# A change to a kernel

A Trainium2 kernel in Tile. Each change is traced through the code before it is run; then its result is given, and at the end why.

## The inputs

From the reference program:

~~~python
D_MODEL = 1024
BATCH = 1
SEQ = 256
DEPTH = 1
HEAD_DIM = 64
N_HEADS_A = 8
N_KV_A = 2
GQA_GROUP = N_HEADS_A // N_KV_A
N_HEADS_B = 8
WIDTH_A = N_HEADS_A * HEAD_DIM
WIDTH_B = N_HEADS_B * HEAD_DIM
KV_WIDTH_A = N_KV_A * HEAD_DIM
IN_WIDTH = WIDTH_A + 2 * KV_WIDTH_A + 3 * WIDTH_B
D_FF = 2816
CONV_WIDTH = 3
GRID_W = 64
ROPE_THETA = 10000.0
ROPE_AXIS_DIM = HEAD_DIM // 2
Q_BLOCK = 128
DIL_BLOCK = 64
DILATED_PATTERNS = ((128, 1), (512, 4), (2048, 16))
NORM_EPS = 1e-6
NEG_INF = -1e30
DEPTH_2 = 2
CTX_LEN = 256
ATT_HEADS = 8
ATT_HEAD_DIM = 64
ATT_QK_DIM = ATT_HEADS * 2 * ATT_HEAD_DIM
ATT_V_DIM = ATT_HEADS * 2 * ATT_HEAD_DIM
ROPE_BASE = 10000.0
ROPE_PAIRS = ATT_HEAD_DIM // 4
SSD_D_INNER = 2 * D_MODEL
SSD_HEAD_DIM = 64
SSD_HEADS = SSD_D_INNER // SSD_HEAD_DIM
SSD_GROUPS = 8
SSD_STATE = 128
SSD_CONV = 5
SSD_CHUNK = 128
SSD_CONV_DIM = SSD_D_INNER + 2 * SSD_GROUPS * SSD_STATE
D_FF_2 = 4 * D_MODEL
N_BRANCH = 2
N_MOD = 6
_drawn_inputs = setup_inputs
def setup_inputs(seed=0):
    out = dict(first_inputs(seed))
    for name, value in second_inputs(seed + 1).items():
        if name != "x":
            out[name + "_2"] = value
    return out
def setup_inputs(seed=0):
    import zlib
    import numpy as np
    out = dict(_drawn_inputs(seed))
    spreads = {}
    factors = {'conv_b': 4.52,
     'norm_mix_g_2': 4.553,
     'conv_b_2': 8.0,
     'ssd_d_2': 8.0,
     'ssd_norm_g_2': 7.683,
     'lambda_q1_2': 4.79,
     'lambda_k1_2': 8.0,
     'lambda_q2_2': 8.0,
     'lambda_k2_2': 8.0,
     'attn_subln_g_2': 8.0}
    for name, (base, spread) in spreads.items():
        noise = np.random.default_rng([zlib.crc32(name.encode()), seed]).standard_normal(out[name].shape)
        drawn = base * np.exp(spread * noise) if base else spread * noise
        out[name] = __import__('jax').numpy.asarray(drawn.astype(out[name].dtype))
    for name, factor in factors.items():
        out[name] = (out[name] * factor).astype(out[name].dtype)
    return out
~~~

## The kernel

This version passes the check below. Parts that the changes do not touch are left out, as marked.

~~~python
import math
from contextlib import ExitStack
from itertools import islice
import numpy as np
import concourse.bacc as bacc
import concourse.bass as bass
import concourse.tile as tile
from concourse import mybir
from concourse.bass_utils import run_bass_kernel_spmd
F32 = mybir.dt.float32
F32R = mybir.dt.float32r
I32 = mybir.dt.int32
# ... lines 13 to 18 left out
P = 128
# ... lines 20 to 51 left out
ROPE1 = np.arange(64).reshape(2, 2, 16).transpose(1, 0, 2).reshape(-1)
SOON = 250
CUTS = [slice(a, b) for a, b in ((0, 2), (2, 4), (4, 6), (6, 8))]
NWARM = 12
NEED_ROWS = 3
B1_STEP = [7] * 12 + [2.8] * 6
# ... lines 58 to 65 stand in the diff
    ([("ga", 0), ("ga", 1), ("ga", 2), ("ga", 3), ("gs", 0)],
     [[("ao", 0)], [("ao", 1)], [("ao", 2)], [("ao", 3)], [("gs", 1)], [], [("gs", 2)], [("gs", 3)]]),
)
class Stream:
    def __init__(self, gen, carry=False):
        self.gen, self.credit, self.carry = gen, 0, carry
    def run(self, columns):
        self.credit = columns + (self.credit if self.carry else 0)
        while self.credit > 0:
            n = next(self.gen, None)
            if n is None:
                break
            self.credit -= n
class Build:
# ... lines 80 to 82 left out
    def pool(self, name, bufs=1, space=None, reuse=None, side=None):
        kw = {} if side is None else {"side": side}
        if space is not None:
# ... lines 86 to 91 left out
        raw = self.wraw.tile([P, 8, 256], F32, tag="raw", name="raw")
# ... lines 93 to 112 left out
        raw = self.wraw.tile([P, 8, 256], F32, tag="raw", name="raw")
        nc.sync.dma_start(raw, src)
        hi = pool.tile([P, 8, 256], F32R, tag="whB", name="whB", bufs=bufs)
# ... lines 116 to 129 left out
    def mm2_g(self, outs, w, x, tok, k0=0, start=True, stop=True):
        kw = dict(skip_group_check=True)
        for k in range(8):
            xh, xl = x[0](k0 + k, tok), x[1](k0 + k, tok)
            for m in range(2):
                whi, wlo = w[m]
                self.mmul(outs[m], whi[:, k, :], xh, stop=False,
                          start=start and k == 0 and (m == 0 or outs[0].tensor is not outs[1].tensor), **kw)
# ... lines 138 to 140 left out
    def mm2(self, *args, **kw):
        for _ in self.mm2_g(*args, **kw):
            pass
    def mmA(self, *args, **kw):
        for _ in self.mmA_g(*args, **kw):
            pass
    def mmH_g(self, out, w, m, x, segs, **kw):
        for t in segs:
            yield from self.mmA_g(out[:, t], w, m, x, t, **kw)
    def mmH(self, *args, **kw):
        for _ in self.mmH_g(*args, **kw):
# ... lines 152 to 162 left out
    def mmB(self, *args, **kw):
        for _ in self.mmB_g(*args, **kw):
# ... lines 165 to 169 left out
    def soon(self):
        return self.tc.high_priority(offset=SOON)
# ... lines 172 to 180 left out
        for _ in range(3):
# ... lines 182 to 199 left out
        ps = self.psA.tile([P, 512], F32, tag="A", name="psw")
        for _ in range(n):
            self.mmul(ps[:, :P], self.one1, self.one1, start=True, stop=True)
    def rstd(self, accs, n, dim, pool, between=None, root=True):
# ... lines 204 to 230 left out
        pr = self.psC.tile([P, 512], F32, tag="C", name="psr")
# ... lines 232 to 251 left out
        self.wraw = es.enter_context(self.pool("wraw", 3))
        self.hp = es.enter_context(self.pool("hp"))
        self.dr = es.enter_context(self.pool("dr", space=DRAM))
        self.mm = es.enter_context(self.pool("mm", 3, space=PSUM))
        self.psA = es.enter_context(self.pool("psA", 2, space=PSUM))
        self.psB = es.enter_context(self.pool("psB", 1, space=PSUM))
        self.psC = es.enter_context(self.pool("psC", 1, space=PSUM))
        self.psD = es.enter_context(self.pool("psD", 1, space=PSUM))
# ... lines 260 to 292 left out
        for _ in self.ada_g(l, j, pool, (self.psD, "D")):
# ... lines 294 to 297 left out
        raw = pool.tile([P, 8, 256], F32, tag="araw", name="araw", bufs=2)
        self.nc.sync.dma_start(raw, self.a["ada"][l, i])
        return raw
    def ada_g(self, l, j, pool, psum, pend=None, raws=()):
        nc = self.nc
        raws = list(raws)
        ps = psum[0].tile([P, 512], F32, tag=psum[1], name="psada")
        for i in range(2):
            raw = raws.pop(0) if raws else self.ada_load1(l, 2 * j + i, pool)
            for kk in range(2):
                for q in range(4):
                    self.mmul(ps[32 * q:32 * q + 32, i * 256:(i + 1) * 256], self.cs[:, 2 * q + kk, :],
                                     raw[:, 2 * q + kk, :], start=kk == 0, stop=kk == 1,
                                     skip_group_check=True)
                yield 1024
        sb = pool.tile([P, 512], F32, tag="adasb", name="adasb")
        nc.scalar.copy(sb, ps)
        def later():
            pt = psum[0].tile([P, 512], F32, tag=psum[1], name="psadat")
            for i in range(4):
                self.transpose(pt[:, i * 128:(i + 1) * 128], sb[:, i * 128:(i + 1) * 128])
            m = self.mod[l][:, 4 * j:4 * j + 4, :]
            nc.vector.tensor_reduce(
                out=m, in_=pt.rearrange("p (t q r) -> p t r q", t=4, q=4)[:, :, 0:2, :], axis=AX.X, op=ADD)
            nc.vector.tensor_tensor(out=m, in0=m, in1=blast(self.vec(f"adab{l}", 4 * j, 4), 2), op=ADD)
        if pend is None:
            later()
        else:
            pend.append(later)
    def modcoef(self, l, which, g, col):
        nc = self.nc
        t = self.cp.tile([P, 8], F32, tag=f"A{which}{col}", name="Acoef")
# ... lines 330 to 332 left out
    def block1(self, xl, xc):
        nc, a = self.nc, self.a
        S = 256
        tk = slice(0, S)
        self.pin = True
        with ExitStack() as es:
            wk = es.enter_context(self.pool("b1", reuse="tile", side="right"))
            wf = es.enter_context(self.pool("wf", side="right"))
            ea = es.enter_context(ExitStack())
            wa = ea.enter_context(self.pool("b1a", reuse="tile"))
# ... lines 343 to 345 left out
            raw = self.wraw.tile([P, 8, 256], F32, tag="raw", name="raw")
            wkv = [wf.tile([P, 8, 256], F32R, tag=n, name=n, bufs=2) for n in ("whB", "wlB")]
# ... lines 348 to 350 left out
            acc = wa.tile([P, S], F32, name="sqa")
            pw = self.psC.tile([P, 512], F32, tag="C", name="psw")
            for _ in range(NWARM):
                self.mmul(pw[:, :P], self.one1, self.one1, start=True, stop=True)
            pskv = self.mm.tile([P, 512], F32, tag="mm", name="pskv")
            with self.tc.manual_schedule(engines={ENG.DVE, ENG.Activation}):
                for ks in CUTS:
# ... lines 358 to 363 left out
                    for t in range(2):
                        for _ in self.mmB_g(pskv[:, t * 256:(t + 1) * 256], wkv, hx, slice(t * 128, (t + 1) * 128),
                                            range(ks.start, ks.stop), t == 0):
                            pass
                for k in range(8):
                    if k == 0:
                        nc.scalar.activation(out=acc, in_=xl[:, k, :], func=AF.Square)
                    else:
                        sq = wa.tile([P, S], F32, tag="sq", name="sq", bufs=4)
# ... lines 373 to 376 left out
            rp = wa.tile([P, 256], F32, name="rp")
# ... lines 378 to 380 left out
            for nm, g in (("q", "qag"), ("k", "kag")):
                gc = wa.tile([P, 2, 64], F32, name="gc" + nm)
                gs = wa.tile([P, 2, 64], F32, name="gs" + nm)
# ... lines 384 to 391 left out
            qT = {nm: wa.tile([P, n, S], F32, name="T" + nm) for nm, n in (("qa", 4), ("qb", 4))}
            kT = {"ka": [wa.tile([P, 2, S], F32, name=f"Tka{i}") for i in range(2)], "kb": [xc[:, 4 * i:4 * i + 4, :] for i in range(2)]}
# ... lines 394 to 397 left out
            vA = wa.tile([P, 2, 128], F32, name="vA")
            vB = wa.tile([P, 2, 512], F32, name="vB")
            sq8 = wa.tile([P, 2, 8], F32, name="sq8")
            pend = []
            def flush():
                while pend:
                    pend.pop(0)()
# ... lines 405 to 409 left out
            def hstat(ps, n):
                sq = wa.tile([P, 2, 4, 64], F32, tag="hsq", name="hsq", bufs=2)[:, :, :n]
                nc.scalar.activation(out=sq, in_=ps, func=AF.Square)
                ms = wa.tile([P, 2, n], F32, tag=f"hms{n}", name="hms", bufs=2)
                nc.vector.tensor_reduce(out=ms, in_=sq, axis=AX.X, op=ADD)
                nc.vector.scalar_tensor_tensor(out=ms, in0=ms, scalar=1.0 / 64, in1=blast(rve, n), op0=MUL, op1=ADD)
                return self.rsqrt(ms.rearrange("p t h -> p (t h)"), wa, 2 * n, tag=f"hn{n}").rearrange("p (t h) -> p t h", t=2)
            def rope(ps, n, tab):
                gc, gs = tab
                y = wa.tile([P, 2, 4, 64], F32, tag="hy", name="hy", bufs=2)[:, :, :n]
                nc.vector.tensor_tensor(out=y, in0=ps, in1=b4(gc, n), op=MUL)
                y2 = wa.tile([P, 2, 4, 64], F32, tag="hy2", name="hy2")[:, :, :n]
                for x in range(2):
                    nc.vector.tensor_tensor(out=y2[:, :, :, 32 * x:32 * x + 32], in0=ps[:, :, :, 32 - 32 * x:64 - 32 * x],
                                            in1=b4(gs[:, :, 32 * x:32 * x + 32], n), op=MUL)
                nc.vector.tensor_tensor(out=y, in0=y, in1=y2, op=ADD)
                return y
            def products(ci):
                w = self.wloadB(a["w_in"][ci], wf, 2) if ci != 7 else w1
# ... lines 429 to 435 stand in the diff
            def turn4(y, dsts, scale=None):
                pt = self.mm.tile([P, 512], F32, tag="mm", name="ptq")
                for i in range(2):
                    for t in range(2):
                        self.transpose(pt[:, i * 256 + t * 128:i * 256 + t * 128 + 128], y[:, t, i * 128:(i + 1) * 128])
                p3 = pt.rearrange("p (i t) -> p i t", i=2)
                for rows, dst in dsts:
                    if scale is None:
# ... lines 444 to 447 left out
            def qk_g(ci, nm, q):
                ps = yield from products(ci)
                ps = ps.rearrange("p (t h d) -> p t h d", t=2, h=4)
                with self.soon():
                    y = qk_norm(ps, nm, q)
                def later():
                    js = slice(2 * q, 2 * q + 2)
                    dsts = [(slice(0, P), qT[nm][:, js, :])] if nm in qT else [(hrow[i], kT[nm][i][:, js, :]) for i in range(2)]
                    with self.soon():
                        turn4(y.rearrange("p t h d -> p t (h d)"), dsts, None if nm == "qa" else self.v1(nm + "c"))
                    ready.add((nm, q))
                pend.append(later)
            def qk_norm(ps, nm, q):
# ... lines 461 to 464 left out
                else:
                    if nm == "qb":
                        nc.vector.tensor_scalar(out=rs, in0=rs, scalar1=0.125, scalar2=None, op0=MUL)
                    y = wa.tile([P, 2, 4, 64], F32, tag="hy", name="hy", bufs=2)
                    nc.vector.tensor_tensor(out=y, in0=ps, in1=h64(rs), op=MUL)
                return y
            def v_g(ci, q):
                ps = yield from products(ci)
# ... lines 473 to 475 left out
                ready.add(("vb", q))
            def kv():
                p3 = pskv.rearrange("p (t c) -> p t c", t=2)
                for t in range(2):
                    nc.scalar.activation(out=vA[:, t, :], in_=p3[:, t, 128:], func=AF.Identity, scale=rt[:, t:t + 1])
# ... lines 481 to 487 stand in the diff
            mix = {"a": [wk.tile([P, 4, S], F32R, name="m" + n) for n in ("hi", "lo")]}
            sm, o, ss = {}, {}, {}
            for grp in "ab":
                sm[grp] = wk.tile([P, 2, 8], F32, name="sm" + grp)
                o[grp] = wk.tile([P, 2, 8, 64], F32, tag="o", name="o" + grp, bufs=2)
                ss[grp] = wk.tile([P, 2, 2], F32, name="ss" + grp)
            po = {}
            def scores(grp, h):
                j, i = h // 2, h % 2
                q_, k_ = (qT["qa"][:, j, :], kT["ka"][i][:, h // 4, :]) if grp == "a" else (qT["qb"][:, j, :], kT["kb"][i][:, j, :])
                ps = self.psA.tile([P, 512], F32, tag="A", name="pss")
                s3 = ps.rearrange("p (t k) -> p t k", t=2)
                for t in range(2):
                    self.mmul(s3[:, t, :], q_[:, t * 128:(t + 1) * 128], k_, start=True, stop=True)
                pr = wa.tile([P, 2, 256], F32, tag="pr", name="pr", bufs=3)
                mx = wa.tile([P, 2], F32, tag="mx", name="mx", bufs=3)
                if grp == "a":
                    nc.vector.tensor_reduce(out=mx, in_=s3, axis=AX.X, op=MAX, negate=True)
                    nc.vector.tensor_tensor(out=mx, in0=mx, in1=sq8[:, :, h], op=MUL)
                    src, sc = s3, [sq8[:, t, h:h + 1] for t in range(2)]
                else:
                    bt = wa.tile([P, 2, 256], F32, tag="bt", name="bt", bufs=2)
                    nc.sync.dma_start(bt, a["alibi"][h])
                    nc.vector.tensor_tensor(out=pr, in0=s3, in1=bt, op=ADD)
                    nc.vector.tensor_reduce(out=mx, in_=pr, axis=AX.X, op=MAX, negate=True)
                    src, sc = pr, [1.0, 1.0]
                for t in range(2):
                    nc.scalar.activation(out=pr[:, t, :], in_=src[:, t, :], func=AF.Exp, scale=sc[t],
                                         bias=mx[:, t:t + 1], accum_out=sm[grp][:, t, h:h + 1])
                return pr
            def turn(pr):
                pt = self.psB.tile([P, 512], F32, tag="B", name="ptp")
                for kt in range(2):
                    for t in range(2):
                        self.transpose(pt[:, kt * 256 + t * 128:kt * 256 + t * 128 + 128], pr[:, t, kt * 128:(kt + 1) * 128])
                pT = wa.tile([P, 2, 256], F32, tag="pT", name="pT", bufs=2)
                nc.scalar.copy(pT, pt.rearrange("p (a b) -> p a b", a=2))
                return pT
            def weigh(grp, h, pT):
                q, hh = h // 4, h % 4
                if hh == 0:
                    po[grp, q] = (self.psC if q == 0 else self.psD).tile([P, 512], F32, tag="CD"[q], name="po")
                ps = po[grp, q]
                for t in range(2):
                    for kt in range(2):
                        v = vA[:, kt, q * 64:(q + 1) * 64] if grp == "a" else vB[:, kt, h * 64:(h + 1) * 64]
                        self.mmul(ps[:, t * 256 + hh * 64:t * 256 + hh * 64 + 64], pT[:, kt, t * 128:(t + 1) * 128], v,
                                  start=kt == 0, stop=kt == 1, skip_group_check=True)
                if hh == 3:
                    hs = slice(4 * q, 4 * q + 4)
                    s = sm[grp][:, :, hs]
                    nc.vector.reciprocal(out=s, in_=s)
                    nc.vector.tensor_tensor(out=o[grp][:, :, hs], in0=ps.rearrange("p (t h d) -> p t h d", t=2, h=4), in1=h64(s), op=MUL)
                    for t in range(2):
                        junk = wk.tile([P, 256], F32, tag="junk", name="junk")
                        nc.scalar.activation(out=junk, in_=o[grp][:, t, hs].rearrange("p h d -> p (h d)"), func=AF.Square,
                                             accum_out=ss[grp][:, t, q:q + 1])
                if h == 7:
                    v = wk.tile([P, 2], F32, name="mv" + grp)
                    nc.vector.tensor_tensor(out=v, in0=ss[grp][:, :, 0], in1=ss[grp][:, :, 1], op=ADD)
                    nc.vector.tensor_scalar(out=v, in0=v, scalar1=1.0 / 512, scalar2=EPS, op0=MUL, op1=ADD)
                    r = self.rsqrt(v, wk, 2, tag="mr" + grp)
                    og = wk.tile([P, 512], F32, tag="og", name="og")
                    nc.sync.dma_start(og, a["oab"]["ab".index(grp)])
                    for t in range(2):
                        v = o[grp][:, t].rearrange("p h d -> p (h d)")
                        nc.vector.scalar_tensor_tensor(out=v, in0=v, scalar=r[:, t:t + 1], in1=og, op0=MUL, op1=MUL)
            def mixed(grp, parts=range(2)):
                if grp == "b":
# ... lines 557 to 563 stand in the diff
                                           o[grp][:, t].rearrange("p h d -> p (h d)")[:, (2 * i + m) * 128:(2 * i + m + 1) * 128])
                    ins = self.split(mhi[:, 2 * i:2 * i + 2], mlo[:, 2 * i:2 * i + 2], pt.rearrange("p (m t) -> p m t", m=2))
                return ins
            wo, pso = {}, {}
            def wout_g(c, half):
                if half == 0:
                    w = self.wloadB(a["w_out"][c], wf, 2)
                    wo[c] = [[v[:, :, m * 128:(m + 1) * 128] for v in w] for m in range(2)]
                    pso[c] = self.mm.tile([P, 512], F32, tag="mm", name="psx")
                for m in range(2):
                    for k in range(4 * half, 4 * half + 4):
                        whi, wlo = wo[c][m]
                        out = pso[c][:, m * 256:(m + 1) * 256]
                        xh, xl_ = [v[:, k - 4 * half, :S] for v in mix["ab"[half]]]
                        self.mmul(out, whi[:, k, :], xh, start=k == 0 and m == 0, stop=False, skip_group_check=True)
                        self.mmul(out, whi[:, k, :], xl_, start=False, stop=False, skip_group_check=True)
                        self.mmul(out, wlo[:, k, :], xh, start=False, stop=k == 7, skip_group_check=True)
                        yield 768
            def stream():
                ad = (n for j in range(NADA) for n in self.ada_g(0, j, wk, (self.mm, "mm"), pend))
                yield from v_g(7, 0)
                yield from qk_g(0, "qa", 0)
                for job in ((qk_g, 1, "qa", 1), (qk_g, 3, "qb", 0), (qk_g, 5, "kb", 0), (qk_g, 4, "qb", 1), (qk_g, 6, "kb", 1), (v_g, 8, 1)):
                    yield from job[0](*job[1:])
# ... lines 588 to 595 stand in the diff
            bg.run(13 * 768)
            pn = self.psC.tile([P, 512], F32, tag="C", name="pst")
            for t in range(2):
                self.mmul(pn[:, t:t + 1], acc[:, t * 128:(t + 1) * 128], self.one1[:, :1], start=True, stop=True,
                          skip_group_check=True)
            rv = wa.tile([P, 2], F32, name="rv")
            nc.vector.tensor_scalar(out=rv, in0=pn[:, :2], scalar1=1.0 / 1024, scalar2=EPS, op0=MUL, op1=ADD)
            rve = wa.tile([P, 2], F32, name="rve")
            nc.vector.tensor_scalar(out=rve, in0=rv, scalar1=EPS, scalar2=None, op0=MUL)
            with self.soon():
                rt = self.rsqrt(rv, wa, 2, tag="rt")
                kv()
            self.ada_start(wk)
            units = [(g, h) for g in "ab" for h in range(8)]
            need = {("a", 0): [("qa", 0)], ("a", 4): [("qa", 1)], ("b", 0): [("qb", 0), ("kb", 0)], ("b", 4): [("qb", 1), ("kb", 1)]}
            n, prs, pts = len(units), {}, {}
            for i in range(n + 2):
                step = B1_STEP[i] * 256
                if i < n:
                    while not all(v in ready for v in need.get(units[i], [])):
                        bg.run(256)
                    if units[i] in need:
                        bg.credit = 0
                        bg.run(NEED_ROWS * 768)
                        bg.credit = 0
                    with self.soon():
                        prs[i] = scores(*units[i])
                bg.run(step)
                if i > 1:
                    grp, h = units[i - 2]
                    while grp == "b" and ("vb", h // 4) not in ready:
                        bg.run(256)
                    with self.soon():
                        weigh(grp, h, pts.pop(i - 2))
                bg.run(step)
# ... lines 631 to 642 stand in the diff
            with self.soon():
                ins = mixed("b")
            with self.tc.issue_after(ins):
                w2 = self.wload(a["w_out"][2])
            mx = [lambda k, t, i=i: mix["ab"[k // 4]][i][:, k % 4, t] for i in range(2)]
            ew = self.es.enter_context(ExitStack())
            wq = ew.enter_context(self.pool("sq2", reuse="tile"))
            sq_ = wq.tile([P, 2, S], F32, name="sqs")
            for c in range(4):
                if c < 2:
                    for _ in wout_g(c, 1):
# ... lines 654 to 659 left out
                else:
                    ps = self.mm.tile([P, 512], F32, tag="mm", name="psx")
                    for m in range(2):
                        if c == 3 and m == 1:
                            ps1 = self.mm.tile([P, 512], F32, tag="mm", name="psx")
# ... lines 665 to 690 left out
            pu = [self.mm.tile([P, 512], F32, tag="mm", name="psu") for _ in range(2)]
# ... lines 692 to 701 left out
        with ExitStack() as es:
# ... lines 703 to 717 left out
            pend = []
            ghi = wk.tile([P, 22, S], F32R, name="ghi")
            glo = wk.tile([P, 22, S], F32R, name="glo")
            for m in range(22):
                ys = []
                if m > 1:
                    w = self.wload(a["w_up"][m], after=after if m == 3 else ())
                    ps = self.mm.tile([P, 512], F32, tag="mm", name="psu")
                    us = [ps[:, i * 256:(i + 1) * 256] for i in range(2)]
                    if m == 2:
                        self.mm2(us, w, hx, tk)
                    else:
                        for i in range(2):
                            self.mmA(us[i], w, i, hx, tk)
                else:
                    us = [wk.tile([P, S], F32, tag=f"cy{i}", name="cu", bufs=4) for i in range(2)]
                    with self.tc.issue_after(after[1]):
                        for i in range(2):
                            nc.vector.tensor_tensor(out=us[i], in0=pu[m][:, i * 256:(i + 1) * 256], in1=rs, op=MUL)
                for i, u in enumerate(us):
                    ci = 2 * m + i
                    y = wk.tile([P, S], F32, tag=f"cy{i}", name="cy", bufs=4)
                    nc.scalar.activation(out=y, in_=u, func=AF.Identity, scale=self.v1("cw", 44 + ci, 1),
                                         bias=self.v1("cb", ci, 1))
                    nc.vector.scalar_tensor_tensor(out=y[:, 1:], in0=u[:, :S - 1], scalar=self.v1("cw", ci, 1),
                                                   in1=y[:, 1:], op0=MUL, op1=ADD)
                    nc.vector.scalar_tensor_tensor(out=y[:, :S - 1], in0=u[:, 1:], scalar=self.v1("cw", 88 + ci, 1),
# ... lines 745 to 749 left out
                while pend:
                    pend.pop()()
                if m in ADA_UP:
                    for _ in self.ada_g(0, NADA + ADA_UP.index(m), wk, (self.psD, "D"), pend):
# ... lines 754 to 758 left out
            accs, A = [], self.modcoef(0, 1, self.vec("nmix0"), 0)
            xa = wk.tile([P, 8, 256], F32, tag="araw", name="xa", bufs=2)
            for c in range(4):
                ps = [self.mm.tile([P, 512], F32, tag="mm", name=f"psd{m}") for m in range(2)]
                for k0, nk in ((0, 8), (8, 8), (16, 6)):
                    w = self.wload(a["w_down"][c, :, k0:k0 + nk, :], nk=nk)
                    for m in range(2):
                        self.mmA(ps[m][:, :S], w, m, gx, tk, nk=nk, k0=k0, start=k0 == 0, stop=k0 == 16)
                for m in range(2):
                    nc.vector.tensor_tensor(out=xl[:, 2 * c + m, :], in0=ps[m][:, :S], in1=xl[:, 2 * c + m, :], op=ADD)
                self.settle(xl[:, 2 * c:2 * c + 2, :], c, accs, lambda c: wk.tile([P, 512], F32, tag="sq" + "0113"[c], name="sqx"), xa, A)
# ... lines 770 to 776 stand in the diff
                    ad = self.ada_g(0, 11, wk, (self.psD, "D"))
                    self.run_g(ad, 2)
            first = self.lead(0, h0, accs, xa, [ad], wd)
        return h0, first
    def modulated(self, wk, x, t0, A, B, hi, lo):
        nc = self.nc
# ... lines 783 to 785 left out
        for k in range(8):
            nc.vector.tensor_scalar(out=xa[:, k, :], in0=x[:, k, :], scalar1=A[:, k:k + 1], scalar2=None, op0=MUL)
# ... lines 788 to 792 left out
    def mix_h(self, l, x, col, wk, h):
        A = self.modcoef(l, 1, self.vec(f"nmix{l}"), col)
        self.modulated(wk, x, 256 * col, A, lambda k: self.mod[l][:, k, col:col + 1], *h)
    def settle(self, x2, c, accs, tile, xa=None, A=None):
# ... lines 797 to 812 left out
        for m in range(2 if xa is not None else 0):
            k = 2 * c + m
            nc.vector.tensor_scalar(out=xa[:, k, :], in0=x2[:, m], scalar1=A[:, k:k + 1], scalar2=None, op0=MUL)
# ... lines 816 to 831 left out
    def run_g(self, g, n=99):
        for _ in islice(g, n):
            pass
    def lead_w(self, l, w):
        raw = self.wraw.tile([P, 8, 256], F32, tag="raw", name="raw")[:, :, :64]
# ... lines 837 to 839 left out
    def lead(self, l, h, accs, xa, ads, wd):
# ... lines 841 to 844 left out
        pd = self.mm.tile([P, 512], F32, tag="mm", name="psdt")
        pk = self.mm.tile([P, 512], F32, tag="mm", name="psk2")
# ... lines 847 to 851 left out
        if l == 0:
            pq = self.mm.tile([P, 512], F32, tag="mm", name="psq2")
# ... lines 854 to 859 left out
        for ad in ads:
            self.run_g(ad)
# ... lines 862 to 868 left out
    def dt_g(self, l, ps, rows, lat_only):
# ... lines 870 to 877 left out
        pt = self.psB.tile([P, 512], F32, tag="B", name="ptdt")
        for c in range(4):
            self.transpose(pt[:, c * 128:(c + 1) * 128], src[:, c * 128:(c + 1) * 128])
        pt = pt.rearrange("p (c j h) -> p c j h", c=4, j=2)
        (v, e), (w1, q), (da, an) = [
            [t[:, :256].rearrange("p (c h) -> p c h", c=4), t[:, 256:].rearrange("p (c h) -> p c h", c=4)] for t in (T("dve"), T("dwq"), T("dda"))]
        nc.vector.tensor_tensor(out=v, in0=pt[:, :, 0], in1=bmid(rows[:, 0, :], 4), op=ADD)
# ... lines 885 to 905 left out
        pc = self.psD.tile([P, 512], F32, tag="D", name="pscs")
# ... lines 907 to 915 left out
        pt = self.psB.tile([P, 512], F32, tag="B", name="ptcs")
# ... lines 917 to 919 left out
        pd = self.psD.tile([P, 512], F32, tag="D", name="psdec")
# ... lines 921 to 929 left out
    def attention(self, l, hx, NQ, psd, psk, psq, wq):
# ... lines 931 to 934 left out
        with ExitStack() as es:
# ... lines 936 to 968 left out
                    ps = self.mm.tile([P, 512], F32, tag="mm", name="psv2")
# ... lines 970 to 973 left out
            def qk_g(h):
# ... lines 975 to 991 left out
                    ps = self.mm.tile([P, 512], F32, tag="mm", name="psk2")
# ... lines 993 to 999 left out
                    ps = self.mm.tile([P, 512], F32, tag="mm", name="psq2")
                    yield from self.mmA_g(ps[:, :NQ], w, 0, hx, slice(0, NQ))
                else:
                    ps = psq
                    yield from self.mmA_g(ps[:, lat], w, 0, hx, lat)
# ... lines 1005 to 1009 left out
            def products():
                for h in range(1, 8):
                    yield from qk_g(h)
                    if h < 7:
                        yield from v_g((h + 1) // 2, (h % 2,))
                for job, tags in zip(PLAN[l][0], 3 * (("khh0", "khh1"), ("klo0", "qhl0"))):
                    yield from self.fill_g(l, [job], hx, None, NQ, wk, tags)
            nu = 2 if lat_only else 4
            groups = [[0], [1]] if lat_only else [[0], [1], [2, 3]]
            head = {}
            def scores(h, us):
                if us[0] == 0:
                    head[h] = (wk.tile([P, 2, 4], F32, tag="sm", name="sm", bufs=2), wk.tile([P, 4], F32, tag="nr", name="nr", bufs=2),
                               self.psC.tile([P, 512], F32, tag="C", name="po2"))
                sm, nr, po = head[h]
                qhl, khh, klo = qk[h]
                n = len(us)
                kw = 512 // n
                pr = []
                for c in range(2):
                    ps = self.psA.tile([P, 512], F32, tag="A", name="pss2")
                    pt_ = wk.tile([P, 512], F32, tag=f"pr{c}", name="pr2", bufs=2)
                    mx = wk.tile([P, 2], F32, tag=f"mx{c}", name="mx2", bufs=2)
                    for i, u in enumerate(us):
                        o, qs, kt = ps[:, i * kw:(i + 1) * kw], slice(u * 128, (u + 1) * 128), slice(512 - kw, 512)
                        self.mmul(o, qhl[c][:, qs], khh[c][:, kt], start=True, stop=False)
                        self.mmul(o, qhl[c][:, qs], klo[c][:, kt], start=False, stop=True)
                    nc.vector.tensor_reduce(out=mx[:, :n], in_=ps.rearrange("p (a b) -> p a b", a=n), axis=AX.X, op=MAX)
                    nc.vector.tensor_scalar(out=mx[:, :n], in0=mx[:, :n], scalar1=-0.125, scalar2=None, op0=MUL)
                    for i, u in enumerate(us):
                        nc.scalar.activation(out=pt_[:, i * kw:(i + 1) * kw], in_=ps[:, i * kw:(i + 1) * kw], func=AF.Exp,
                                             scale=0.125, bias=mx[:, i:i + 1], accum_out=sm[:, c, u:u + 1])
                    pr.append(pt_)
                u0, u1 = us[0], us[-1] + 1
                nc.vector.reciprocal(out=nr[:, u0:u1], in_=sm[:, 1, u0:u1])
                nc.vector.scalar_tensor_tensor(out=nr[:, u0:u1], in0=sm[:, 0, u0:u1], scalar=nlam, in1=nr[:, u0:u1],
                                               op0=MUL, op1=MUL)
                for i, u in enumerate(us):
                    sl = slice(i * kw, (i + 1) * kw)
                    nc.vector.scalar_tensor_tensor(out=pr[0][:, sl], in0=pr[1][:, sl], scalar=nr[:, u:u + 1],
                                                   in1=pr[0][:, sl], op0=MUL, op1=ADD)
                return pr[0]
            def turn(pr):
                pb = self.psB.tile([P, 512], F32, tag="B", name="ptp2")
                for i in range(4):
                    self.transpose(pb[:, i * 128:(i + 1) * 128], pr[:, i * 128:(i + 1) * 128])
                pT = wk.tile([P, 4, 128], F32, tag="pT", name="pT2", bufs=2)
                nc.scalar.copy(pT, pb.rearrange("p (a b) -> p a b", a=4))
                return pT
            def weigh(h, us, pT):
                V = Vs[h // 2][0]
                ve = slice((h % 2) * 128, (h % 2) * 128 + 128)
                po = head[h][2]
                nk = 4 // len(us)
                for i, u in enumerate(us):
                    for kt in range(nk):
                        self.mmul(po[:, u * 128:(u + 1) * 128], pT[:, i * nk + kt, :], V[:, 4 - nk + kt, ve],
                                  start=kt == 0, stop=kt == nk - 1)
            def headnorm(h):
                sm, nr, po = head[h]
                ss = wk.tile([P, 4], F32, tag="ss", name="ss", bufs=2)
                junk = wk.tile([P, 128], F32, tag="junk", name="junk")
                for u in range(nu):
                    nc.scalar.activation(out=junk, in_=po[:, u * 128:(u + 1) * 128], func=AF.Square, accum_out=ss[:, u:u + 1])
                s0 = sm[:, 0, :nu]
                nc.vector.tensor_tensor(out=nr[:, :nu], in0=s0, in1=s0, op=MUL)
                nc.vector.tensor_scalar(out=ss[:, :nu], in0=ss[:, :nu], scalar1=1.0 / 128, scalar2=None, op0=MUL)
                nc.vector.scalar_tensor_tensor(out=ss[:, :nu], in0=nr[:, :nu], scalar=EPS, in1=ss[:, :nu], op0=MUL, op1=ADD)
                rs = self.rsqrt(ss[:, :nu], wk, nu)
                o2 = wk.tile([P, 4, 128], F32, tag="o2", name="o2", bufs=2)
                nc.vector.tensor_tensor(out=o2[:, :nu, :], in0=po[:, :nu * 128].rearrange("p (u e) -> p u e", u=nu),
                                        in1=blast(rs, 128), op=MUL)
                return o2
            def headout(h, o2):
                pb = self.psD.tile([P, 512], F32, tag="D", name="pto2")
                for u in range(nu):
                    self.transpose(pb[:, u * 128:(u + 1) * 128], o2[:, u, :])
                if not lat_only or h % 2 == 0:
                    head["o"] = (self.op.tile([P, 512], F32R, tag="op", name="ahi"), self.op.tile([P, 512], F32R, tag="op", name="alo"))
                ohi, olo = head["o"]
                o = slice((h % 2) * 256, (h % 2) * 256 + 256) if lat_only else slice(0, 512)
                ahi, alo = ohi[:, o], olo[:, o]
                nc.scalar.activation(out=ahi, in_=pb[:, :NQ], func=AF.Identity, scale=gsub)
                nc.vector.scalar_tensor_tensor(out=alo, in0=pb[:, :NQ], scalar=gsub, in1=ahi.bitcast(F32), op0=MUL, op1=SUB)
                att.append((ahi, alo))
# ... lines 1095 to 1097 left out
            for _ in qk_g(0):
                pass
            for _ in v_g(0, (1, 0)):
                pass
            self.pin = True
            bg = Stream(products())
            step = (24 * 512 * 2 + 24 * NQ) / (3 * len(groups))
            units = [(h, us) for h in range(8) for us in groups]
            n, prs, pts, done = len(units), {}, {}, None
            for i in range(n + 2):
                if i < n:
# ... lines 1109 to 1132 stand in the diff
    def att_out_g(self, l, hx, att, NQ, c, wk, saved):
        nc, a = self.nc, self.a
        tq = slice(0, NQ)
        ax = (lambda k, t: att[k][0][:, t], lambda k, t: att[k][1][:, t])
        ths = []
        if saved:
# ... lines 1139 to 1142 left out
        else:
            yield from self.gate_g(l, "ga", hx, NQ, c, wk, ("th", "th"), ths, None)
        w = self.wload(a["w_ao"][l, c])
        for m in range(2):
            t = slice(m * NQ % 512, m * NQ % 512 + NQ)
            if t.start == 0:
                ps = self.mm.tile([P, 512], F32, tag="mm", name="psao")
            yield from self.mmA_g(ps[:, t], w, m, ax, tq)
            if t.stop == 512:
                th = ths.pop(0)
# ... lines 1153 to 1158 left out
    def gate_g(self, l, g, hx, NQ, c, wk, tags, ths, dst):
# ... lines 1160 to 1162 left out
        for m in range(2):
            t = slice(m * NQ % 512, m * NQ % 512 + NQ)
            if t.start == 0:
                ps = self.mm.tile([P, 512], F32, tag="mm", name="ps" + g)
            yield from self.mmA_g(ps[:, t], w, m, hx, tq)
            if t.stop == 512:
# ... lines 1169 to 1171 left out
                if dst is not None:
                    nc.scalar.dma_start(self.rows(dst, c, m, NQ), self.cols(th, NQ))
    def fill_g(self, l, jobs, hx, att, NQ, wk, tags=("th", "th")):
        for job, c in jobs:
            if job in ("o", "ao"):
                yield from self.att_out_g(l, hx, att, NQ, c, wk, job == "ao")
            else:
                yield from self.gate_g(l, job, hx, NQ, c, wk, tags, [], self.gsd if job == "gs" else self.t2d)
    def ssd(self, l, hx, NQ, att):
# ... lines 1181 to 1183 left out
        self.yd = None if lat_only else self.dr.tile([8, P, 512], F32, tag="yd", name="yd")
        ys = []
        SQ = self.ssq = self.cp.tile([P, 512], F32, tag="ssq", name="ssq")
        with ExitStack() as es:
# ... lines 1188 to 1205 left out
            def front_g(g):
# ... lines 1207 to 1209 left out
                ps = self.mm.tile([P, 512], F32, tag="mm", name="psB")
                yield from self.mmA_g(ps, w, 0, hx, slice(0, 512))
                conv(ps, 512, 16 + g, BT)
                ps = self.mm.tile([P, 512], F32, tag="mm", name="psC")
                yield from self.mmA_g(ps[:, tq], w, 1, hx, tq)
# ... lines 1215 to 1217 left out
                for j in range(2):
                    t = wk.tile([P, 512], F32, tag=f"xT{j}", name="xT", bufs=2)
                    pool, tag = (self.psA, "A") if g == 0 and j else (self.mm, "mm")
                    ps = pool.tile([P, 512], F32, tag=tag, name="psxs")
                    yield from self.mmA_g(ps, w, j, hx, slice(0, 512))
# ... lines 1223 to 1225 left out
            def z_g(g, us):
                w = self.wload(a["w_z"][l, g])
                for j in range(2):
                    t = slice(j * NQ % 512, j * NQ % 512 + NQ)
                    if t.start == 0:
                        ps = self.mm.tile([P, 512], F32, tag="mm", name="psz")
                    yield from self.mmA_g(ps[:, t], w, j, hx, tq)
                    if t.stop == 512:
# ... lines 1234 to 1236 left out
                        us.append(u)
            fronts = {}
            for _ in front_g(0):
                pass
            def products(g, us):
                if g < 7:
                    yield from front_g(g + 1)
                yield from z_g(g, us)
                yield from self.fill_g(l, PLAN[l][1][g], hx, att, NQ, wk)
                if g == 7:
                    self.so = [self.so_g(l, ys, NQ, 0, 0)]
                    for _ in range(6):
                        yield next(self.so[0][1])
            self.pin = True
            nch = 2 if lat_only else 4
            for g in range(8):
                us = []
                bg = Stream(products(g, us))
# ... lines 1255 to 1263 stand in the diff
                Bt = wk.tile([P, 4, 128], F32, tag="Bt", name="Bt", bufs=1)
                nc.scalar.copy(Bt, pb.rearrange("p (c n) -> p c n", c=4))
                pcb = self.psC.tile([P, 512], F32, tag="C", name="pscb")
                for c in range(nch):
                    ck = slice(c * 128, (c + 1) * 128)
                    self.mmul(pcb[:, ck], BT[:, ck], CT[:, ck], start=True, stop=True)
                bg.run(step)
# ... lines 1271 to 1276 left out
                for c2 in range(2):
# ... lines 1278 to 1286 left out
                    bg.run(step)
# ... lines 1288 to 1293 left out
                def state(xw, c, d0, d1, ps=None, stop=True):
                    start = ps is None
                    if start:
                        ps = self.psD.tile([P, 512], F32, tag="D", name="psst")
# ... lines 1298 to 1300 left out
                def advance(ps, c, d, h):
                    t = wk.tile([P, 4, 64], F32, tag="hst", name="hst", bufs=7)
                    src = ps[:, d * 256:(d + 1) * 256].rearrange("p (h e) -> p h e", h=4)
                    if h is None:
# ... lines 1305 to 1335 left out
                def output(c, E, R):
                    if c % 2 == 0 or not lat_only:
                        py_[0] = self.psA.tile([P, 512], F32, tag="A", name="psy").rearrange("p (j t) -> p j t", j=2)
                    py = py_[0]
                    for j in range(2):
                        ops = [(xd[c][:, 0], E[:, 1])] + [(hin[d, c], R[:, d]) for d in range(2) if hin[d, c] is not None]
# ... lines 1342 to 1352 left out
                order = (2, 3, 0, 1)[4 - nch:]
                ready = {}
                xw = wx(2, 0, 2)
                bg.run(step)
# ... lines 1357 to 1363 left out
                bg.run(step)
# ... lines 1365 to 1424 left out
            ps = [(self.psA if c == 1 and j else self.mm).tile([P, 512], F32, tag="A" if c == 1 and j else "mm", name="psso")
                  for j in range(NQ // 256)]
# ... lines 1427 to 1434 left out
    def merge_mlp(self, l, hx, ys, NQ, xsrc, es_x, es_op):
# ... lines 1436 to 1443 left out
        with ExitStack() as es:
# ... lines 1445 to 1499 left out
            A = [self.modcoef(l, 4, self.vec(f"nmlp{l}"), col) for col in cols]
            B = lambda col, k, n=1: self.mod[l][:, 24 + k:24 + k + n, col]
# ... lines 1502 to 1514 left out
                ps = self.mm.tile([P, 512], F32, tag="mm", name="pso")
# ... lines 1516 to 1544 left out
        with ExitStack() as es:
# ... lines 1546 to 1554 left out
                ps = self.mm.tile([P, 512], F32, tag="mm", name="psm1")
# ... lines 1556 to 1573 left out
                        ps = self.mm.tile([P, 512], F32, tag="mm", name="psm1")
# ... lines 1575 to 1591 left out
                        ps = self.mm.tile([P, 512], F32, tag="mm", name="psm2")
# ... lines 1593 to 1607 left out
            if last:
                pss = [[self.mm.tile([P, 512], F32, tag="mm", name="psm1") for m in range(2)],
                       [self.psA.tile([P, 512], F32, tag="A", name="psm1") for m in range(2)]]
# ... lines 1611 to 1618 left out
            else:
                up1(0, ctx, w1[0])
                ad = self.ada_g(1, 0, ar, (self.psD, "D"), raws=[self.ada_load1(1, 0, ar)])
# ... lines 1622 to 1632 left out
            if not last:
# ... lines 1634 to 1637 left out
                ad = self.ada_g(1, 11, ar, (self.psD, "D"))
# ... lines 1639 to 1655 left out
    def layer(self, l, xs, h, first, es_x, es_new):
        nc = self.nc
        NQ = 512 if l == 0 else 256
# ... lines 1659 to 1672 left out
    def run(self):
        nc, a = self.nc, self.a
        self.setup()
        ex = ExitStack()
        xp = ex.enter_context(self.pool("x0", side="right"))
        xl = xp.tile([P, 8, 256], F32, name="xl")
        self.vb1 = xp.tile([P, B1_N], F32, name="vb1")
        nc.scalar.dma_start(self.vb1, a["vb1"])
        xc = xp.tile([P, 8, 256], F32, name="xc")
        h, first = self.block1(xl, xc)
        ex1 = ExitStack()
        xs, h, first = self.layer(0, [xl, xc], h, first, ex, ex1)
        if self.stop == "l0":
            nc.sync.dma_start(a["out"], xs[0])
            nc.sync.dma_start(a["outc"], xs[1])
            ex1.close()
            return
        ex2 = ExitStack()
        self.layer(1, xs, h, first, ex1, ex2)
        ex2.close()
# ... lines 1693 to 1696 left out
    b1 = np.zeros((P, B1_N), np.float32)
# ... lines 1698 to 1809 left out
~~~

## The check

Each version is built for the chip and then run in the instruction-level simulator with its race detector on. The run must end, and the outputs must be finite and agree with the reference within bounds. A version can fail by a data race, a semaphore race, a deadlock, NaN or inf, wrong values, a read of memory that it has not written, or a refusal by the build. The simulator fills memory that was never written with NaN and refuses most reads of bytes that still belong to an earlier tile. Tile gives a tile its slot at its first write; tiles of one tag take their slots in the order in which the code first writes them, while other ready work may be reordered; a deadlock over slots is found when the kernel is built.

## Change 1, to the kernel above

~~~diff
--- before.py
+++ after.py
@@ -58,8 +58,8 @@
 FL = (4, 6)
 U0, U1 = 6, 4
 AF_K = 5
-NADA = 4
-ADA_UP = (8, 10, 12, 15, 18)
+NADA = 5
+ADA_UP = (8, 11, 14, 17)
 DT_STEP = (1, 3, 4, 5, 6, 7, 8)
 PLAN = (
     ([("gs", 0), ("gs", 1), ("gs", 2)], [[("o", 0)], [("o", 1)], [("o", 2)], [("o", 3)], [], [], [], [("gs", 3)]]),
@@ -429,7 +429,7 @@
                 ps = self.mm.tile([P, 512], F32, tag="mm", name="psqk")
                 for t in range(2):
                     for i, n in enumerate(self.mmB_g(ps[:, t * 256:(t + 1) * 256], w, hx, slice(t * 128, (t + 1) * 128))):
-                        if t == 1 and i in FL and ci != 7 and pend:
+                        if t == 1 and i in FL and ci not in (7, 0) and pend:
                             pend.pop(0)()
                         yield n
                 return ps
@@ -481,7 +481,7 @@
                 ps = p3[:, :, :128].rearrange("p t (h d) -> p t h d", h=2)
                 rs = hstat(ps, 2)
                 y = rope(ps, 2, tabs["k"])
-                yd = wa.tile([P, 2, 2, 2, 64], F32, tag="hy2", name="yd")
+                yd = wa.tile([P, 2, 2, 2, 64], F32, tag="pr", name="yd", bufs=3)
                 for i in range(2):
                     nc.vector.tensor_tensor(out=yd[:, :, :, i, :], in0=y, in1=h64(rs), op=MUL)
                 pend.append(lambda: turn4(yd.rearrange("p t b i d -> p t (b i d)"), [(hrow[i], kT["ka"][i]) for i in range(2)]))
@@ -557,7 +557,7 @@
                     mix["b"] = [self.hp.tile([P, 8, 512], F32R, tag="h" + n, name="m" + n) for n in ("hi", "lo")]
                 mhi, mlo = [v[:, :, :S] for v in mix[grp]]
                 for i in parts:
-                    pt = (self.mm if grp == "a" else self.psA).tile([P, 512], F32, tag="mm" if grp == "a" else "A", name="ptm")
+                    pt = self.psA.tile([P, 512], F32, tag="A", name="ptm")
                     for m in range(2):
                         for t in range(2):
                             self.transpose(pt[:, m * 256 + t * 128:m * 256 + t * 128 + 128],
@@ -588,8 +588,10 @@
                     yield from islice(ad, 2)
                 yield from islice(ad, 2)
                 flush()
-                for c in range(2):
-                    yield from wout_g(c, 0)
+                yield from wout_g(0, 0)
+                yield from islice(ad, 4)
+                flush()
+                yield from wout_g(1, 0)
                 yield from ad
                 flush()
             bg = Stream(stream(), True)
@@ -631,12 +633,9 @@
                 with self.soon():
                     if 0 < i <= n:
                         pts[i - 1] = turn(prs.pop(i - 1))
-                    if i == 11:
-                        mixed("a", (0,))
+                    if i in (11, 12):
+                        mixed("a", (i - 11,))
                 bg.run(step)
-                if i == 11:
-                    with self.soon():
-                        mixed("a", (1,))
             ea.close()
             self.whl = self.es.enter_context(self.pool("whl", 4, reuse="tile"))
             bg.run(1e9)
@@ -770,7 +769,7 @@
                 while pend:
                     pend.pop()()
                 if c < 2:
-                    for _ in self.ada_g(0, NADA + 5 + c, wk, (self.psD, "D"), pend):
+                    for _ in self.ada_g(0, NADA + len(ADA_UP) + c, wk, (self.psD, "D"), pend):
                         pass
                 elif c == 2:
                     wd = self.lead_w(0, wk.tile([P, 8, 128], F32R, name="wdt"))
@@ -1109,24 +1108,28 @@
                     h, us = units[i]
                     while h not in qk:
                         bg.run(256)
-                    prs[i] = scores(h, us)
+                    with self.soon():
+                        prs[i] = scores(h, us)
                 if i in DT_STEP:
                     next(dt, None)
                 bg.run(step)
-                if done is not None:
-                    headout(*done)
-                    done = None
-                if i > 1:
-                    h, us = units[i - 2]
-                    weigh(h, us, pts.pop(i - 2))
-                    if us[-1] == nu - 1:
-                        done = (h, headnorm(h))
+                with self.soon():
+                    if done is not None:
+                        headout(*done)
+                        done = None
+                    if i > 1:
+                        h, us = units[i - 2]
+                        weigh(h, us, pts.pop(i - 2))
+                        if us[-1] == nu - 1:
+                            done = (h, headnorm(h))
                 bg.run(step)
-                if 0 < i <= n:
-                    pts[i - 1] = turn(prs.pop(i - 1))
+                with self.soon():
+                    if 0 < i <= n:
+                        pts[i - 1] = turn(prs.pop(i - 1))
                 bg.run(step)
             bg.run(2 * step)
-            headout(*done)
+            with self.soon():
+                headout(*done)
             bg.run(1e9)
             self.pin = False
         return att
@@ -1255,9 +1258,9 @@
                 total = 48 * NQ + (24 * (1536 + NQ) if g < 7 else 0) + 48 * NQ * sum(2 if j == "o" else 1 for j, _ in PLAN[l][1][g])
                 if g == 7:
                     total += 36 * NQ
-                step = total / (9 + 2 * nch)
+                step = total / ((9 if g else 11) + 2 * nch)
                 BT, CT, xT = fronts.pop(g)
-                bg.run(step)
+                bg.run(step if g else 3 * step)
                 pb = self.psB.tile([P, 512], F32, tag="B", name="ptB")
                 for c in range(4):
                     self.transpose(pb[:, c * 128:(c + 1) * 128], BT[:, c * 128:(c + 1) * 128])
~~~

### Trace

1. The diff in order.
   - `NADA` goes 4→5 and `ADA_UP` 5→4 entries: these are the ada jobs `j` and the columns of `mod`.
   - `products`: the hook for `pend` is now also off for `ci == 0`.
   - `kv`: `yd` moves from tag `hy2` to tag `pr`, bufs 3.
   - `mixed`: `ptm` for group a moves from `mm` to `psA`.
   - `stream`: four ada yields and a `flush()` go between `wout_g(0, 0)` and `wout_g(1, 0)`.
   - Unit loop: part 1 of `mixed("a")` moves from the end of i=11 to i=12, before the last `bg.run`.
   - Down loop: the ada index is now `NADA + len(ADA_UP) + c`.
   - `attention`: `soon()` is put round scores, weigh, headout and turn.
   - `ssd`: smaller `step`, and 3 steps before `ptB` at g=0.

2. Is every ada job still run once? Block 1 runs j=0..4. The up loop runs 5+0..5+3 = 5..8, the down loop 9+0 and 9+1, and `lead` gets 11. That is 0..11, twelve jobs of four columns, 48 in all. The last up job, m=17, puts its `later` on `pend`, and m=18 drains it. Covered.

3. Can `kT["ka"]` be read before it is written, now that ci=0 pops nothing? `kv()` runs after 13 yields, inside `v_g(7, 0)`, and appends the ka turn. `qk_g(0)` then appends the qa0 turn. `pend` is [ka, qa0]. At ci=1, t=1, index 4 pops ka and index 6 pops qa0. `ready.add(("qa", 0))` happens in the second, and `scores("a", 0)` waits in Python for it. FIFO order puts ka first, so the read follows the write.

4. Does the longer life of `yd` block a slot? `rope` for qa0 writes a new `y2` in tag `hy2` (one slot) before the ka turn. With `yd` in `hy2` that would matter. In `pr`, `yd` has [P,2,2,2,64] = 512 floats, as has `pr` [P,2,256], so the three slots do not grow. The score tiles of `pr` are first written after the ka turn in code order, so `yd` is released without them. At the two pops `mm` holds the psqk of ci=1 and two short `ptq` tiles, which fits three slots.

5. Is `mix["a"]` part 1 written before `wout_g(0, 0)` reads it? k=0,1 read part 0 and k=2,3 read part 1. The body of `mmB_g` is left out. One yield of 768 per k (three matmuls of 256 columns) is taken, in line with the hook indices 4 and 6 and `13 * 768`. One `products` is then 16×768 = 12288, and an ada yield is 1024.
   - At i=0 qa0 becomes ready at yield 47. The run of 2304 then takes one yield of 768 and two ada yields, giving 48×768+2048 = 38912.
   - Work before `wout_g(0, 0)` totals 8×12288+14×1024 = 112640.
   - i=0..3 add 12×1792 = 21504, target 60416. The stream stops at 60928. At i=4 2304 more gives 63232.
   - i=4..7: target 84736, stop 84992. At i=8 2304 more gives 87296.
   - i=8..11: target 108800. `v_g(8, 1)` ends at 108544, and one ada yield brings 109568.

6. Continue at i=12. Readiness of qb1 and kb1: the first is popped in ci=6, the second in ci=8, both past, so no extra runs. The run of 2304 takes three ada yields and ends exactly at 112640; credit is reset to 0. The first `bg.run(716.8)` resumes: `flush()`, then k=0, credit −51.2. The second gives credit 665.6: k=1, credit −102.4. Then comes `turn(11)` and `mixed("a", (1,))`. The third run has credit 614.4: k=2. So k=0,1 use part 0, written at i=11, and k=2 follows part 1. The margin is zero yields, but the order holds.

7. Are the operands of `mixed("a")` ready? `weigh("a", 7)` is at i=9 and scales `o["a"]`; the mixes are at 11 and 12. `ptm` now shares two `A` slots with `pss`. `pss` of unit 11 is freed by the bias add into `pr`, which precedes everything that `ptm` feeds. No cycle.

8. Do the `mm` slots hold in the new stream? After 14 ada yields psada3 is live, and flush uses a short psadat2. `wout_g(0, 0)` opens pso0. Four more yields finish psada3, copy it out and open psada4 (yields 17, 18). `flush()` uses psadat3 as the third slot and releases it. pso1 takes it. The last two yields finish psada4, its copy frees the slot, and psadat4 takes it. At most three are live, and each release that a next `mm` tile of this stream needs depends only on earlier work.

9. PSUM bits. Each ada `start=kk == 0` clears the bits of its bank and quadrant. The Trainium skill (PSUM) says a first matmul clears bits, not data, so the finished half i=0 stays when i=1 starts. The stream's pauses interleave other tiles only, in other banks. `ptm` holds transposes, which accumulate nothing.

10. `soon()` in `attention` alters priority, with `bg.run` still outside. The `C`, `D`, `A` and `B` tiles keep their code order of first write, and data dependencies remain. `headout` still precedes `weigh` and the next `headnorm`. No index changes.

11. `ssd` at g=0, layer 0: total is 24576+49152+49152 = 122880, `step` = 122880/19 = 6467, three steps 19402. If `mmA_g` costs 24×512 = 12288 per half, `front_g(1)` now reaches `conv(ps, 512, 17, BT)` before the transposes of `BT` of group 0. With the old 7228 it did not. In layer 1, 67584/15×3 = 13517 also passes 12288. Does BT(1) overwrite BT(0)? A new tile in the old one's slot waits for the old one's release, so no bytes are mixed. Whether its tag has two slots stands in left-out lines. With one slot, the transposes and `pcb` matmuls of group 0 do not depend on that conv and can go as other ready work. `xT` has two slots. The printed lines show no cycle.

12. Weighing: the riskiest access is `mix["a"]` part 1, closed by `if i in (11, 12)` standing before the third run of i=12. The early BT write stays a residual slot risk, resting on an unseen line. No printed line leads to a fault, so a pass is expected.

Verdict before the run: it passes the check (chance of passing: 81 in 100).

### Result

The version passed the check. It also gave the right result on a Trainium2 chip.

## Why change 1 passed

A near version deadlocked:

~~~text
DeadlockException: Deadlock detected!
Tile whB_1653 (needed by I-1655, InstTensorCopy from kernel.py::168) is waiting for a slot of tag 'whB' (without tag= or offset=, a tile's tag is its name) of pool 'wf' (bufs=2); all of that tag's slots are held by whB_1348, whB_1450.
Tile raw_1760 (needed by I-1761, InstDMACopy from kernel.py::93) is waiting for a slot of tag 'raw' (without tag= or offset=, a tile's tag is its name) of pool 'wraw' (bufs=3); all of that tag's slots are held by raw_1613, raw_1651, raw_1659.
[cut]
~~~

From that version to this one:

~~~diff
--- before.py
+++ after.py
@@ -589,6 +589,8 @@
                 yield from islice(ad, 2)
                 flush()
-                for c in range(2):
-                    yield from wout_g(c, 0)
+                yield from wout_g(0, 0)
+                yield from islice(ad, 4)
+                flush()
+                yield from wout_g(1, 0)
                 yield from ad
                 flush()
~~~

The tightest place is ada jobs 3 and 4 beside the two open `pso` tiles. Tag `adasb` sits in `wk`, one buffer, and `mm` has three. After 14 ada yields `psada` of job 3 is half done.

In the near version `wout_g(0, 0)` and `wout_g(1, 0)` both ran first, so pso0 and pso1 held two `mm` slots until their half 1. `yield from ad` then finished job 3 (`sb` copied, `later` only appended) and filled `psada` of job 4. Its copy into `sb` needs the `adasb` slot. That slot is freed by the first `later`, whose `psadat` needs an `mm` slot; pso0, pso1 and psada4 held all three. The half-1 matmuls that would free `pso` come later in the code.

The printed message names only `whB` and `raw`. Likely whB_1348 and whB_1450 are the weights of `wo[0]` and `wo[1]`, still waiting for half 1; the pair on `adasb` and `mm` would be in the cut part. Why half 1 could not overtake is in left-out lines, perhaps `self.pin`.

Here `yield from islice(ad, 4)` and `flush()` empty `adasb` while only pso0 and psada4 hold `mm`. The rule, slots against the release of a tile's last reader, comes from the code and the build message.

The trace in hindsight. The forecast was right. Step 8 decided it: its `mm` count (pso0, psada4, then psadat3, with pso1 afterwards) is correct. It never names the one-buffer tag `adasb`, which makes the new `flush()` necessary rather than tidy. Steps 5 and 6 recount correctly (112640; k=2 after part 1), but their yield sizes rest on the left-out body of `mmB_g`. Step 11 rests on the left-out slot count of BT; the pass settles that no slot deadlock arises there.

To carry over. When a generator defers the reader of a one-buffer staging tile and another job is added, check that the deferred reader can get its own PSUM slot before the next job's copy, counting accumulators held open for a later half.
